# Expert slot positions computed from the combined routing mask with first-tile work started early, and earlier release of the attention region to the expert weight stream

A Trainium2 kernel in raw Bass, reviewed for correctness before it was run.

## The reference

~~~python
import math
import jax, jax.numpy as jnp
from jax import lax
import numpy as np
D_MODEL = 1024
BATCH = 1
SEQ = 256
DEPTH = 1
NSA_HEADS = 8
NSA_KV_GROUPS = 2
NSA_HPG = NSA_HEADS // NSA_KV_GROUPS
NSA_HEAD_DIM = 64
CMP_BLOCK = 32
CMP_STRIDE = 16
CMP_HIDDEN = 256
SLC_BLOCK = 64
SLC_TOPK = 16
WINDOW = 512
Q_BLOCK = 128
GDN_HEADS = 4
GDN_HEAD_DIM = 128
GDN_CONV = 4
GDN_CHUNK = 64
N_EXPERTS = 32
TOP_K = 4
D_EXPERT = 1024
SWIGLU_LIMIT = 7.0
SWIGLU_ALPHA = 1.702
MOE_ROW_BLOCK = 256
EPS = 1e-6
NEG = -1e30
NSA_WIDTH = NSA_HEADS * NSA_HEAD_DIM
NSA_KV_WIDTH = NSA_KV_GROUPS * NSA_HEAD_DIM
GDN_WIDTH = GDN_HEADS * GDN_HEAD_DIM
MIX_WIDTH = NSA_WIDTH + GDN_WIDTH
IN_SPLITS = (NSA_WIDTH, NSA_KV_WIDTH, NSA_KV_WIDTH, NSA_KV_WIDTH, NSA_KV_WIDTH, NSA_KV_WIDTH,
             NSA_KV_WIDTH, 3 * NSA_HEADS, 3 * GDN_WIDTH, GDN_WIDTH, GDN_HEADS, GDN_HEADS)
IN_WIDTH = sum(IN_SPLITS)
kernel_name = 'hybrid_nsa_gdn_moe_block'
def rms_norm(x, g):
    xf = x.astype(jnp.float32)
    y = xf * lax.rsqrt(jnp.mean(xf * xf, axis=-1, keepdims=True) + EPS)
    return (y * g.astype(jnp.float32)).astype(x.dtype)
def l2_norm(x):
    return x * lax.rsqrt(jnp.sum(x * x, axis=-1, keepdims=True) + EPS)
def masked_probs(s, mask):
    s = jnp.where(mask, s.astype(jnp.float32), NEG)
    m = jnp.max(s, axis=-1, keepdims=True)
    p = jnp.where(mask, jnp.exp(s - m), 0.0)
    return p / jnp.maximum(jnp.sum(p, axis=-1, keepdims=True), 1e-30)
def nsa_compress(u, pos, w1, b1, w2, b2):
    B, T = u.shape[:2]
    n_cmp = (T - CMP_BLOCK) // CMP_STRIDE + 1
    idx = jnp.arange(n_cmp)[:, None] * CMP_STRIDE + jnp.arange(CMP_BLOCK)[None, :]
    kv = u.reshape(B, T, NSA_KV_GROUPS, NSA_HEAD_DIM)
    blocks = kv[:, idx] + pos[:, None, :]
    blocks = blocks.transpose(0, 3, 1, 2, 4).reshape(B, NSA_KV_GROUPS, n_cmp, CMP_BLOCK * NSA_HEAD_DIM)
    hid = jax.nn.gelu(blocks @ w1 + b1)
    return hid @ w2 + b2
def nsa_mixer(u_q, u_kc, u_vc, u_ks, u_vs, u_kw, u_vw, u_gate, q_norm_g, kc_norm_g, ks_norm_g, kw_norm_g,
              ck_pos, ck_w1, ck_b1, ck_w2, ck_b2, cv_pos, cv_w1, cv_b1, cv_w2, cv_b2):
    B, T = u_q.shape[:2]
    G, HPG, DH = NSA_KV_GROUPS, NSA_HPG, NSA_HEAD_DIM
    n_slc = T // SLC_BLOCK
    n_top = min(SLC_TOPK, n_slc)
    q = rms_norm(u_q.reshape(B, T, G, HPG, DH), q_norm_g) * (DH ** -0.5)
    q = q.transpose(0, 2, 3, 1, 4)
    gate = jax.nn.sigmoid(u_gate.reshape(B, T, G, HPG, 3)).transpose(0, 2, 3, 1, 4)
    kc = rms_norm(nsa_compress(u_kc, ck_pos, ck_w1, ck_b1, ck_w2, ck_b2), kc_norm_g)
    vc = nsa_compress(u_vc, cv_pos, cv_w1, cv_b1, cv_w2, cv_b2)
    n_cmp = kc.shape[2]
    ks = rms_norm(u_ks.reshape(B, T, G, DH), ks_norm_g).transpose(0, 2, 1, 3).reshape(B, G, n_slc, SLC_BLOCK, DH)
    vs = u_vs.reshape(B, T, G, DH).transpose(0, 2, 1, 3).reshape(B, G, n_slc, SLC_BLOCK, DH)
    pad = ((0, 0), (0, 0), (WINDOW, 0), (0, 0))
    kw = jnp.pad(rms_norm(u_kw.reshape(B, T, G, DH), kw_norm_g).transpose(0, 2, 1, 3), pad)
    vw = jnp.pad(u_vw.reshape(B, T, G, DH).transpose(0, 2, 1, 3), pad)
    cmp_start = jnp.arange(n_cmp) * CMP_STRIDE
    cmp_end = cmp_start + CMP_BLOCK - 1
    slc_start = jnp.arange(n_slc) * SLC_BLOCK
    overlap = ((cmp_start[:, None] < slc_start[None, :] + SLC_BLOCK) &
               (cmp_start[:, None] + CMP_BLOCK > slc_start[None, :])).astype(jnp.float32)
    blk = jnp.arange(n_slc)
    bi = jnp.arange(B)[:, None, None, None]
    gi = jnp.arange(G)[None, :, None, None]
    def q_block(i):
        s0 = i * Q_BLOCK
        qb = lax.dynamic_slice_in_dim(q, s0, Q_BLOCK, axis=3)
        gb = lax.dynamic_slice_in_dim(gate, s0, Q_BLOCK, axis=3)
        t = s0 + jnp.arange(Q_BLOCK)
        sc = jnp.einsum('bghqd,bgcd->bghqc', qb, kc)
        pc = masked_probs(sc, cmp_end[None, :] <= t[:, None])
        oc = jnp.einsum('bghqc,bgcd->bghqd', pc.astype(vc.dtype), vc)
        imp = jnp.einsum('bghqc,cn->bgqn', pc, overlap)
        cur = t // SLC_BLOCK
        imp = jnp.where(slc_start[None, :] > t[:, None], NEG, imp)
        forced = (blk[None, :] == 0) | (blk[None, :] == cur[:, None]) | (blk[None, :] == cur[:, None] - 1)
        imp = jnp.where(forced, -NEG, imp)
        _, sel = lax.top_k(imp, n_top)
        ksel = ks[bi, gi, sel]
        vsel = vs[bi, gi, sel].reshape(B, G, Q_BLOCK, n_top * SLC_BLOCK, DH)
        pos = sel[..., None] * SLC_BLOCK + jnp.arange(SLC_BLOCK)
        smask = (pos <= t[None, None, :, None, None]).reshape(B, G, 1, Q_BLOCK, n_top * SLC_BLOCK)
        ss = jnp.einsum('bghqd,bgqnsd->bghqns', qb, ksel).reshape(B, G, HPG, Q_BLOCK, n_top * SLC_BLOCK)
        ps = masked_probs(ss, smask)
        osl = jnp.einsum('bghqk,bgqkd->bghqd', ps.astype(vsel.dtype), vsel)
        kwb = lax.dynamic_slice_in_dim(kw, s0, WINDOW + Q_BLOCK, axis=2)
        vwb = lax.dynamic_slice_in_dim(vw, s0, WINDOW + Q_BLOCK, axis=2)
        kpos = s0 - WINDOW + jnp.arange(WINDOW + Q_BLOCK)
        wmask = (kpos[None, :] <= t[:, None]) & (kpos[None, :] > t[:, None] - WINDOW) & (kpos[None, :] >= 0)
        sw = jnp.einsum('bghqd,bgkd->bghqk', qb, kwb)
        pw = masked_probs(sw, wmask)
        ow = jnp.einsum('bghqk,bgkd->bghqd', pw.astype(vwb.dtype), vwb)
        return gb[..., 0:1] * oc + gb[..., 1:2] * osl + gb[..., 2:3] * ow
    outs = lax.map(q_block, jnp.arange(T // Q_BLOCK))
    return outs.transpose(1, 0, 4, 2, 3, 5).reshape(B, T, NSA_WIDTH)
def causal_dwconv(x, w):
    k = w.shape[0]
    return lax.conv_general_dilated(x, w[:, None, :], window_strides=(1,), padding=[(k - 1, 0)],
                                    dimension_numbers=('NWC', 'WIO', 'NWC'), feature_group_count=x.shape[-1])
def chunk_gated_delta(q, k, v, g, beta):
    B, H, T, DK = q.shape
    DV = v.shape[-1]
    C = GDN_CHUNK
    N = T // C
    q = q.reshape(B, H, N, C, DK)
    k = k.reshape(B, H, N, C, DK)
    v = v.reshape(B, H, N, C, DV)
    g = jnp.cumsum(g.reshape(B, H, N, C), axis=-1)
    beta = beta.reshape(B, H, N, C)
    kb = k * beta[..., None]
    vb = v * beta[..., None]
    incl = jnp.tril(jnp.ones((C, C), bool))
    strict = jnp.tril(jnp.ones((C, C), bool), -1)
    decay = jnp.exp(jnp.where(incl, g[..., :, None] - g[..., None, :], -jnp.inf))
    lmat = jnp.where(strict, jnp.einsum('bhncd,bhnsd->bhncs', kb, k) * decay, 0.0)
    eye = jnp.broadcast_to(jnp.eye(C, dtype=q.dtype), lmat.shape)
    tinv = lax.linalg.triangular_solve(eye + lmat, eye, left_side=True, lower=True, unit_diagonal=True)
    u = jnp.einsum('bhncs,bhnse->bhnce', tinv, vb)
    w = jnp.einsum('bhncs,bhnsd->bhncd', tinv, kb * jnp.exp(g)[..., None])
    qk = jnp.where(incl, jnp.einsum('bhncd,bhnsd->bhncs', q, k) * decay, 0.0)
    qg = q * jnp.exp(g)[..., None]
    kd = k * jnp.exp(g[..., -1:] - g)[..., None]
    gl = jnp.exp(g[..., -1])
    def step(S, xs):
        qg_i, kd_i, u_i, w_i, qk_i, gl_i = xs
        v_new = u_i - jnp.einsum('bhcd,bhde->bhce', w_i, S)
        o_i = jnp.einsum('bhcd,bhde->bhce', qg_i, S) + jnp.einsum('bhcs,bhse->bhce', qk_i, v_new)
        S = S * gl_i[..., None, None] + jnp.einsum('bhcd,bhce->bhde', kd_i, v_new)
        return S, o_i
    xs = (jnp.moveaxis(qg, 2, 0), jnp.moveaxis(kd, 2, 0), jnp.moveaxis(u, 2, 0),
          jnp.moveaxis(w, 2, 0), jnp.moveaxis(qk, 2, 0), jnp.moveaxis(gl, 2, 0))
    s0 = jnp.zeros((B, H, DK, DV), jnp.float32)
    _, o = lax.scan(step, s0, xs)
    return jnp.moveaxis(o, 0, 2).reshape(B, H, T, DV)
def gdn_mixer(u_qkv, u_z, u_a, u_b, conv_w, a_log, dt_bias, out_norm_g):
    B, T = u_qkv.shape[:2]
    H, D = GDN_HEADS, GDN_HEAD_DIM
    qkv = jax.nn.silu(causal_dwconv(u_qkv, conv_w)).astype(jnp.float32)
    q, k, v = jnp.split(qkv, 3, axis=-1)
    q, k, v = (a.reshape(B, T, H, D).transpose(0, 2, 1, 3) for a in (q, k, v))
    q = l2_norm(q) * (D ** -0.5)
    k = l2_norm(k)
    beta = jax.nn.sigmoid(u_b.astype(jnp.float32)).transpose(0, 2, 1)
    g = (-jnp.exp(a_log.astype(jnp.float32)) *
         jax.nn.softplus(u_a.astype(jnp.float32) + dt_bias.astype(jnp.float32))).transpose(0, 2, 1)
    o = chunk_gated_delta(q, k, v, g, beta).transpose(0, 2, 1, 3)
    o = rms_norm(o, out_norm_g) * jax.nn.silu(u_z.astype(jnp.float32).reshape(B, T, H, D))
    return o.reshape(B, T, GDN_WIDTH).astype(u_qkv.dtype)
def expert_ffn(xb, wg, bg, wu, bu, wd, bd):
    gate = jnp.minimum(xb @ wg + bg, SWIGLU_LIMIT)
    up = jnp.clip(xb @ wu + bu, -SWIGLU_LIMIT, SWIGLU_LIMIT)
    glu = gate * jax.nn.sigmoid(gate * SWIGLU_ALPHA)
    return ((up + 1.0) * glu) @ wd + bd
def moe_ffn(h, w_router, b_router, w_gate, b_gate, w_up, b_up, w_down, b_down):
    N, D = h.shape
    R = MOE_ROW_BLOCK
    logits = (h @ w_router + b_router).astype(jnp.float32)
    top_val, top_idx = lax.top_k(logits, TOP_K)
    gates = jax.nn.softmax(top_val, axis=-1)
    nk = N * TOP_K
    flat_e = top_idx.reshape(-1)
    order = jnp.argsort(flat_e)
    e_sorted = flat_e[order]
    tok_sorted = order // TOP_K
    gate_sorted = gates.reshape(-1)[order]
    counts = jnp.bincount(flat_e, length=N_EXPERTS)
    starts = jnp.cumsum(counts) - counts
    pcounts = (counts + R - 1) // R * R
    pends = jnp.cumsum(pcounts)
    pstarts = pends - pcounts
    dest = pstarts[e_sorted] + jnp.arange(nk) - starts[e_sorted]
    n_rows = (nk + R - 1) // R * R + N_EXPERTS * R
    n_blocks = n_rows // R
    row_tok = jnp.zeros((n_rows,), jnp.int32).at[dest].set(tok_sorted.astype(jnp.int32))
    row_gate = jnp.zeros((n_rows,), jnp.float32).at[dest].set(gate_sorted)
    blk_e = jnp.minimum(jnp.searchsorted(pends, jnp.arange(n_blocks) * R, side='right'), N_EXPERTS - 1)
    xs = h[row_tok].reshape(n_blocks, R, D)
    def run(args):
        xb, e = args
        return expert_ffn(xb, w_gate[e], b_gate[e], w_up[e], b_up[e], w_down[e], b_down[e])
    ys = lax.map(run, (xs, blk_e)).reshape(n_rows, D)
    ys = ys * row_gate[:, None].astype(ys.dtype)
    return jnp.zeros((N, D), h.dtype).at[row_tok].add(ys)
def setup_inputs(seed: int = 0) -> dict:
    key = jax.random.key(seed)
    keys = iter(list(jax.random.split(key, 64)))
    def normal(shape, scale):
        return jax.random.normal(next(keys), shape, jnp.float32) * scale
    def gain(shape):
        return 1.0 + normal(shape, 0.02)
    L, D, DH = DEPTH, D_MODEL, NSA_HEAD_DIM
    flat = CMP_BLOCK * DH
    dt = jnp.exp(jax.random.uniform(next(keys), (L, GDN_HEADS), jnp.float32, math.log(1e-3), math.log(1e-1)))
    a_log = jnp.log(jax.random.uniform(next(keys), (L, GDN_HEADS), jnp.float32, 1.0, 16.0))
    return {
        'x': normal((BATCH, SEQ, D), 1.0),
        'attn_norm_g': gain((L, D)),
        'w_in': normal((L, D, IN_WIDTH), D ** -0.5),
        'nsa_q_norm_g': gain((L, DH)),
        'nsa_kc_norm_g': gain((L, DH)),
        'nsa_ks_norm_g': gain((L, DH)),
        'nsa_kw_norm_g': gain((L, DH)),
        'cmp_k_pos': normal((L, CMP_BLOCK, DH), 0.1),
        'cmp_k_w1': normal((L, flat, CMP_HIDDEN), flat ** -0.5),
        'cmp_k_b1': normal((L, CMP_HIDDEN), 0.01),
        'cmp_k_w2': normal((L, CMP_HIDDEN, DH), CMP_HIDDEN ** -0.5),
        'cmp_k_b2': normal((L, DH), 0.01),
        'cmp_v_pos': normal((L, CMP_BLOCK, DH), 0.1),
        'cmp_v_w1': normal((L, flat, CMP_HIDDEN), flat ** -0.5),
        'cmp_v_b1': normal((L, CMP_HIDDEN), 0.01),
        'cmp_v_w2': normal((L, CMP_HIDDEN, DH), CMP_HIDDEN ** -0.5),
        'cmp_v_b2': normal((L, DH), 0.01),
        'nsa_out_norm_g': gain((L, NSA_WIDTH)),
        'gdn_conv_w': normal((L, GDN_CONV, 3 * GDN_WIDTH), GDN_CONV ** -0.5),
        'gdn_a_log': a_log,
        'gdn_dt_bias': dt + jnp.log(-jnp.expm1(-dt)),
        'gdn_out_norm_g': gain((L, GDN_HEAD_DIM)),
        'w_out': normal((L, MIX_WIDTH, D), MIX_WIDTH ** -0.5),
        'ffn_norm_g': gain((L, D)),
        'router_w': normal((L, D, N_EXPERTS), D ** -0.5),
        'router_b': normal((L, N_EXPERTS), 0.01),
        'exp_w_gate': normal((L, N_EXPERTS, D, D_EXPERT), D ** -0.5),
        'exp_b_gate': normal((L, N_EXPERTS, D_EXPERT), 0.01),
        'exp_w_up': normal((L, N_EXPERTS, D, D_EXPERT), D ** -0.5),
        'exp_b_up': normal((L, N_EXPERTS, D_EXPERT), 0.01),
        'exp_w_down': normal((L, N_EXPERTS, D_EXPERT, D), D_EXPERT ** -0.5),
        'exp_b_down': normal((L, N_EXPERTS, D), 0.01),
    }
def reference(x, attn_norm_g, w_in, nsa_q_norm_g, nsa_kc_norm_g, nsa_ks_norm_g, nsa_kw_norm_g,
              cmp_k_pos, cmp_k_w1, cmp_k_b1, cmp_k_w2, cmp_k_b2,
              cmp_v_pos, cmp_v_w1, cmp_v_b1, cmp_v_w2, cmp_v_b2,
              nsa_out_norm_g, gdn_conv_w, gdn_a_log, gdn_dt_bias, gdn_out_norm_g, w_out,
              ffn_norm_g, router_w, router_b, exp_w_gate, exp_b_gate, exp_w_up, exp_b_up,
              exp_w_down, exp_b_down):
    B, T, D = x.shape
    splits = [int(s) for s in np.cumsum(IN_SPLITS)[:-1]]
    for l in range(DEPTH):
        h = rms_norm(x, attn_norm_g[l])
        u = h @ w_in[l]
        (u_q, u_kc, u_vc, u_ks, u_vs, u_kw, u_vw, u_gate,
         u_qkv, u_z, u_a, u_b) = jnp.split(u, splits, axis=-1)
        o_nsa = nsa_mixer(u_q, u_kc, u_vc, u_ks, u_vs, u_kw, u_vw, u_gate,
                          nsa_q_norm_g[l], nsa_kc_norm_g[l], nsa_ks_norm_g[l], nsa_kw_norm_g[l],
                          cmp_k_pos[l], cmp_k_w1[l], cmp_k_b1[l], cmp_k_w2[l], cmp_k_b2[l],
                          cmp_v_pos[l], cmp_v_w1[l], cmp_v_b1[l], cmp_v_w2[l], cmp_v_b2[l])
        o_nsa = rms_norm(o_nsa, nsa_out_norm_g[l])
        o_gdn = gdn_mixer(u_qkv, u_z, u_a, u_b, gdn_conv_w[l], gdn_a_log[l], gdn_dt_bias[l], gdn_out_norm_g[l])
        x = x + jnp.concatenate([o_nsa, o_gdn], axis=-1) @ w_out[l]
        h = rms_norm(x, ffn_norm_g[l])
        y = moe_ffn(h.reshape(B * T, D), router_w[l], router_b[l], exp_w_gate[l], exp_b_gate[l],
                    exp_w_up[l], exp_b_up[l], exp_w_down[l], exp_b_down[l])
        x = x + y.reshape(B, T, D)
    return x
_drawn_inputs = setup_inputs
def setup_inputs(seed=0):
    import zlib
    import numpy as np
    out = dict(_drawn_inputs(seed))
    spreads = {}
    factors = {'nsa_q_norm_g': 2.773,
     'nsa_kc_norm_g': 18.996,
     'nsa_ks_norm_g': 2.676,
     'nsa_kw_norm_g': 5.609,
     'cmp_k_b1': 5.755,
     'cmp_k_b2': 37.003,
     'gdn_out_norm_g': 12.6,
     'exp_b_gate': 30.189,
     'exp_b_up': 29.943,
     'exp_b_down': 29.556,
     'cmp_v_b1': 6.129,
     'cmp_v_b2': 6.952,
     'nsa_out_norm_g': 9.609,
     'router_b': 2.729,
     'ffn_norm_g': 3.165}
    for name, (base, spread) in spreads.items():
        noise = np.random.default_rng([zlib.crc32(name.encode()), seed]).standard_normal(out[name].shape)
        drawn = base * np.exp(spread * noise) if base else spread * noise
        out[name] = __import__('jax').numpy.asarray(drawn.astype(out[name].dtype))
    for name, factor in factors.items():
        out[name] = (out[name] * factor).astype(out[name].dtype)
    return out
~~~

## The kernel before

This version passed the check below.

Parts that the change does not touch are left out, as marked.

~~~python
from contextlib import ExitStack
import concourse.bass as bass
from concourse import mybir
F32 = mybir.dt.float32
I32 = mybir.dt.int32
ACT = mybir.ActivationFunctionType
ALU = mybir.AluOpType
AX = mybir.AxisListType
P = 128
SEQ = 256
D = 1024
T2 = SEQ // P
KC = D // P
EPS = 1e-6
BIG = 1e30
DH = 64
NE = 32
CAP = 64
ROUNDS = SEQ // CAP
FRONT_SLOTS = 4
SLOTS = 10
PAIRS = NE // 2
QUADS = NE // 4
CHUNKS = 24
HD = 128
LEVELS = 7
NCMP = 15
C_ID = 0
C_IO = C_ID + P
C_ONE = C_IO + CAP
C_TRI = C_ONE + P
C_STR = C_TRI + P
C_CM = C_STR + P
C_DM = C_CM + 2 * P
C_LV = C_DM + P
C_M0 = C_LV + (LEVELS - 1) * P
C_CA = C_M0 + P
C_CX = C_CA + 2 * 16
C_END = C_CX + 2 * 16
V_CONV = 0
V_OUTG = 48
V_POS = 52
V_FG = 84
V_END = 92
B_G12 = 0
B_KCG = B_G12 + 12 * DH
B_GDN = B_KCG + DH
B_RB = B_GDN + HD
B_AL = B_RB + NE
B_DT = B_AL + 4
B_END = B_DT + 4
B_B1 = 0
B_B2 = B_B1 + 256
B_CEND = B_B2 + 2 * DH
SLABS = ["c", "b", "a", "q1", "q0", "q2", "z", "w1k", "w1v", "wo_nsa", "wo_gdn"]
PIECES = {"c": 2, "wo_nsa": 2}
QKV = [2, 3, 0, 1, 4, 5]
LAST_USER = {("qkv", 1): "q0", ("qkv", 3): "q1", ("qkv", 5): "q2", ("uc", 1): "c", ("ub", 1): "b", ("ua", 1): "a",
             ("uz", 1): "z", ("hid",): "w1v", ("yg", 1, 1): "wo_gdn", ("yn", 1, 1): "wo_nsa",
             ("s1",): "qk_turned", ("yn", 1, 0): "attention", ("o", 1): "scan", ("oT", 1): "inverse",
             ("lg", 1): "turned_input", ("pos",): "tables"}
REGIONS = {"qk_turned": 4, "attention": 5, "inverse": 6, "scan": 7, "turned_input": 8, "tables": 9}
EXPERT_RING = [3, 0, 4, 5, 7, 1, 6, 2]
ONCE = [8, 9]
def slab_plan():
    uses, landed, plan = [0] * SLOTS, [0] * SLOTS, {}
    for i, name in enumerate(SLABS):
        s = i % FRONT_SLOTS
        landed[s] += 16 * PIECES.get(name, 1)
        plan[name] = (s, landed[s], uses[s])
        uses[s] += 1
    for name, s in REGIONS.items():
        plan[name] = (s, 0, 0)
        uses[s] += 1
    return plan, uses, landed
def expert_plan(uses, landed):
    uses, landed, out = list(uses), list(landed), []
    n = len(EXPERT_RING)
    order = EXPERT_RING + ONCE + [EXPERT_RING[q % n] for q in range(n, 2 * CHUNKS - len(ONCE))]
    for s in order:
        landed[s] += 16
        out.append((s, uses[s], landed[s]))
        uses[s] += 1
    return out[:CHUNKS], out[CHUNKS:]
def attn_steps():
    return [(t, b, g) for t in range(T2) for b in range(2) for g in range(2)]
PROJ = [("qkv", i) for i in QKV[1:]] + [("uz", t) for t in range(T2)]
def pe_front_order():
    j = [("hT", t, i) for t in range(T2) for i in range(2)]
    j += [("uc", t) for t in range(T2)] + [("vecT",)] + [("ub", t) for t in range(T2)]
    j += [("ua", 0), ("gc",), ("gb", 0), ("gb", 1), ("ua", 1)] + [("qkv", QKV[0]), ("qT", 0), ("kT", 0)]
    for i, (t, b, g) in enumerate(attn_steps()):
        if i == 3:
            j += [("nat", 0, 1), ("nat", 1, 1), ("qT", 1), ("kT", 1)]
        elif i == 5:
            j += [("xT", 0, 1), ("xT", 1, 1), ("kk", 0), ("kk", 1), ("nat", 0, 0), ("nat", 1, 0)]
        elif i == 6:
            j += [("cmpT",)]
        elif i == 7:
            j += [("xT", 0, 0), ("xT", 1, 0), ("qk", 0), ("qk", 1), ("nat", 0, 2), ("nat", 1, 2), ("T0", 0), ("T0", 1)]
        if (b, g) == (0, 0):
            j += [("OT", t)]
        j += [("s", t, b, g, k) for k in range(2)]
        if i > 0:
            tt, bb, gg = attn_steps()[i - 1]
            j += [("pT", tt, bb, gg, s) for s in range(tt + 1)]
        if i < len(PROJ):
            j += [PROJ[i]]
    j += [("hid",), ("P", 1, 0), ("P", 1, 1), ("pT", 1, 1, 1, 0), ("pT", 1, 1, 1, 1)]
    fill = {1: [], 2: [("hidT",)], 3: [("cmp2",)], 4: [("kcT",)], 5: [], 6: [("pcT", 0)]}
    for lv in range(1, LEVELS):
# ... lines 112 to 116 left out
        if lv == 4:
            j += [("sc", 0), ("sc", 1)]
    j += [("uv",), ("wT",), ("pcT", 1), ("s1",), ("o", 0), ("v1",), ("ss", 0), ("yn", 0, 0), ("ss", 1), ("oT", 0), ("yn", 0, 1),
          ("o", 1), ("yn", 1, 0), ("yn", 1, 1), ("yg", 0, 0), ("oT", 1), ("yg", 0, 1),
          ("yg", 1, 0), ("x2T", 0, 0), ("x2T", 0, 1), ("yg", 1, 1), ("lg", 0), ("x2T", 1, 0), ("x2T", 1, 1), ("lg", 1), ("pos",)]
    return j
def bank_plan():
# ... lines 124 to 133 left out
def hybrid_block(nc, a, out):
# ... lines 135 to 143 left out
    with ctx:
        def sb(name, cols, dt=F32):
            return ctx.enter_context(nc.sbuf_tensor(name, [P, cols], dt))
        sems = {}
        def sem(name):
            if name not in sems:
                sems[name] = ctx.enter_context(nc.semaphore(name))
# ... lines 151 to 159 left out
        late[9] = tables[:, C_ONE:]
        cst = tables[:, 0:C_END]
        bc = tables[:, C_END:C_END + B_END]
        rw = tables[:, C_END + B_END:C_END + B_END + KC * NE]
        vnew_ = tables[:, C_ONE + 3072:]
        assert C_END + B_END + KC * NE <= C_ONE + 3072
        st = sb("st", 664)
        cnt_i = sb("cnt_i", 1, I32)
        def at(name, lo, n):
            return ring[:, REGIONS[name] * 4096 + lo:REGIONS[name] * 4096 + lo + n]
        rD = at("qk_turned", 0, 3072)
        kgd = at("qk_turned", 3072, 1024)
        attn = at("attention", 0, 3072)
        bst = at("attention", 3072, 1024)
        rC = at("inverse", 0, 12 * (SEQ + 3))
        vT = at("inverse", 3108, V_END)
        bcc = at("inverse", 3200, B_CEND)
        w2 = at("inverse", 3840, 4 * DH)
        vn = at("scan", 0, 1024)
        dec = at("scan", 1024, 1024)
        scan = at("scan", 2048, 1536)
        vec = at("scan", 2048, P)
        gain = nsa[:, 3904:4928]
        gain2 = nsa[:, 0:1024]
        ident = cst[:, C_ID:C_ID + P]
        ones = cst[:, C_ONE:C_ONE + P]
        xt = x[:, :].rearrange("p (t d) -> p t d", t=T2)
        h = rA[:, :].rearrange("p (t d) -> p t d", t=T2)
# ... lines 188 to 281 left out
        ps = [ctx.enter_context(nc.psum_tensor(f"bank{b}", [P, 512], F32)) for b in range(8)]
# ... lines 283 to 323 left out
        def _(sp):
# ... lines 325 to 355 left out
            sp.dma_start(xt[:, 1, :], xi[1]).then_inc(sem("x1_landed"), 16)
            sp.dma_start(cst[:, 0:C_ONE], a["const_table"][:, 0:C_ONE]).then_inc(sem("ident_landed"), 16)
            load("c")
            row(B_DT, 4, "gdn_dt_bias")
            row(B_AL, 4, "gdn_a_log")
            load("b")
            sp.dma_start(cst[:, C_ONE:], a["const_table"][:, C_ONE:]).then_inc(sem("const_landed"), 16)
            sp.dma_start(vec[V_CONV:V_CONV + 48, :],
                         a["gdn_conv_w"][0].rearrange("j (m p) -> (j m) p", p=P)).then_inc(sem("vec_landed"), 16)
# ... lines 365 to 389 left out
            for i, nm in enumerate(("exp_b_gate", "exp_b_down", "exp_b_up")):
                sp.dma_start(btab[NE * i:NE * (i + 1), :], a[nm][0]).then_inc(sem("btab_landed"), 16)
            for name in SLABS[5:]:
                load(name)
            full(sp, ("hidT",))
            sp.dma_start(gain2, a["ffn_norm_g"][0].partition_broadcast(P)).then_inc(sem("gain2_landed"), 16)
            def quad(it, ip, first=False):
                for q in range(CHUNKS):
                    s, uses, _ = chunk(it, q, first)
# ... lines 399 to 421 left out
        def _(pe):
            order = iter(pe_front_order())
            def take(job):
                nxt = next(order)
                assert nxt == job, (nxt, job)
# ... lines 427 to 521 left out
            def values(p):
                t, b, _ = steps[2 * p]
                for s in range(t + 1):
                    for g in range(2):
                        copied(pe, ("pT", t, b, g, s))
                        vals = (ub[:, s, 384 + DH * g:384 + DH * (g + 1)], uc[:, s, DH * g:DH * (g + 1)])[b]
                        m = pe.matmul(ps[6 + t][64 * g:64 * g + 64, :], vals, pT(t, g)[:, s, :],
                                      start=((b, s) == (0, 0)), stop=False, skip_group_check=True)
                m.then_inc(sem("pT_used"), 1)
            def cmp_hidden():
# ... lines 532 to 534 left out
                pe.wait_ge(landed[sv], vv)
                o = take(("hid",))
                for j in range(8):
                    for hf in range(2):
                        for v, s in ((0, sk), (1, sv)):
                            row = 64 * v + 32 * hf
                            m = pe.matmul(o[row:row + 32, 0:256], two_heads(cx[:, v, 8 * hf + j]),
                                          ringv(s).rearrange("p (j n) -> p j n", j=16)[:, 8 * hf + j, :],
                                          start=(j == 0), stop=(j == 7), skip_group_check=True)
                            if (v, hf, j) == (0, 1, 7):
                                m.then_inc(freed[sk], 1)
                done(m, ("hid",))
            turn_nsa(0)
            for i, (t, b, g) in enumerate(steps):
                if i == 3:
                    turn_nat(1)
# ... lines 551 to 555 left out
                elif i == 6:
                    o = take(("cmpT",))
                    for v in range(2):
                        for tt in range(T2):
# ... lines 560 to 569 left out
                if (b, g) == (0, 0):
                    take(("OT", t))
                    copied(pe, ("qT", t)), copied(pe, ("kT", t))
                for k in range(2):
                    o = take(("s", t, b, g, k))
                    n = P * (t + 1)
                    m = pe.matmul(o[:, 0:2 * n], qT[:, 2 * g + k, t * P:(t + 1) * P], kbd[:, b, g, :, 0:n],
                                  start=True, stop=True)
                    done(m, ("s", t, b, g, k))
                if i > 0:
                    turn_weights(i - 1)
                if i < len(PROJ):
                    name, j = PROJ[i]
                    if name == "qkv":
# ... lines 584 to 593 left out
            for t in range(T2):
                level_input(1, t)
            turn_weights(len(steps) - 1)
            def cmp_hidden_turned():
                pe.wait_ge(sem("hid_ready"), 1)
                o = take(("hidT",))
                for j in range(2):
                    m = pe.transpose(o[:, j * P:(j + 1) * P], hid[:, j * P:(j + 1) * P], ident)
                done(m, ("hidT",))
            def cmp_output():
                copied(pe, ("hidT",))
                pe.wait_ge(sem("w2_landed"), 32)
                o = take(("cmp2",))
                for v in range(2):
                    for j in range(2):
# ... lines 609 to 611 left out
            def cmp_keys_turned():
                pe.wait_ge(sem("kcn_ready"), 1)
                o = take(("kcT",))
                done(pe.transpose(o[0:64, 0:64], kcn[0:64, :], ident[0:64, 0:64]), ("kcT",))
            def cmp_scores(t):
                copied(pe, ("kcT",))
                o = take(("sc", t))
                for k in range(4):
                    m = pe.matmul(o[:, 32 * k:32 * k + 32], qT[:, k, t * P:(t + 1) * P], kcb[:, k // 2, :, :],
                                  start=True, stop=True)
                done(m, ("sc", t))
            def cmp_weights(t):
                pe.wait_ge(sem("pc_ready"), t + 1)
                o = take(("pcT", t))
                for k in range(4):
                    m = pe.transpose(o[0:64, k * P:(k + 1) * P], two_heads(pc[:, k, :, :]), ident)
                done(m, ("pcT", t))
            def cmp_values(t):
                copied(pe, ("pcT", t))
                pe.wait_ge(sem("vc_ready"), 1)
                done(pe.matmul(ps[6 + t][:, :], vcb[0:64, :], pcT[0:64, :], start=False, stop=True,
                               skip_group_check=True), ("OT", t))
            for lv in range(1, LEVELS):
                if lv > 1:
                    for t in range(T2):
                        level_input(lv, t)
                        turn4(("UT", lv - 1, t), lambda hd: invT[t][:, hd, :])
                if lv == 2:
                    cmp_hidden_turned()
                elif lv == 3:
                    cmp_output()
                elif lv == 4:
                    cmp_keys_turned()
                elif lv == 6:
                    cmp_weights(0)
                for t in range(T2):
                    copied(pe, ("P", lv, t))
                    if lv > 1:
                        copied(pe, ("UT", lv - 1, t))
                    if lv < LEVELS - 1:
                        heads(("TP", lv, t), [invU[t]], [invP[t]])
                    else:
                        heads(("PU", lv, t), [invP[t]], [invU[t]])
                if lv == 1:
                    values(len(steps) // 2 - 1)
                elif lv == 4:
                    cmp_scores(0)
                    cmp_scores(1)
            def token_norm(t):
                copied(pe, ("OT", t))
                o = take(("ss", t))
                for k in range(4):
                    m = pe.matmul(o[:, 0:1], osq[:, t, k, :], ones[:, 0:1], start=(k == 0), stop=(k == 3))
                done(m, ("ss", t))
            def project(name, t, n):
                lo, sl = {"yg": (4, "wo_gdn"), "yn": (0, "wo_nsa")}[name]
                s, val, _ = slab[sl]
                w = ringv(s).rearrange("p (k n) -> p k n", k=4)
                pe.wait_ge(landed[s], val)
                if lo:
                    copied(pe, ("oT", t))
                else:
                    pe.wait_ge(sem("mixn_ready"), t + 1)
                o = take((name, t, n))
                for k in range(4):
                    m = pe.matmul(o[:, :], mixT[:, lo + k, t * P:(t + 1) * P], w[:, k, n * 512:(n + 1) * 512],
                                  start=(k == 0), stop=(k == 3))
                done(m, (name, t, n))
            def turn_gdn(t):
                pe.wait_ge(sem("og_ready"), t + 1)
                turn4(("oT", t), lambda hd: og[:, t, hd, :])
            def turn_x2(t, i):
                copied(pe, ("yg", t, i)), copied(pe, ("yn", t, i))
                turn4(("x2T", t, i), lambda c: xt[:, t, (4 * i + c) * P:(4 * i + c + 1) * P])
            def router(t):
                pe.wait_ge(sem("rw_ready"), 1)
                copied(pe, ("x2T", t, 0)), copied(pe, ("x2T", t, 1))
                o = take(("lg", t))
                for c in range(KC):
                    m = pe.matmul(o[:, 0:NE], x2T[:, c, t * P:(t + 1) * P], rw[:, c * NE:(c + 1) * NE],
                                  start=(c == 0), stop=(c == KC - 1))
                done(m, ("lg", t))
            copied(pe, ("PU", LEVELS - 1, 0))
            copied(pe, ("nat", 0, 2))
            heads(("uv",), [invU[0]], [v4[:, 0]])
            copied(pe, ("PU", LEVELS - 1, 1))
            pe.wait_ge(sem("kgd_ready"), 1)
            heads(("wT",), [kg], [invU[1]])
            cmp_values(0)
            cmp_weights(1)
            copied(pe, ("uv",))
            pe.wait_ge(sem("qg_ready"), 1)
            heads(("s1",), [kd], [vnew[:, 0]])
            heads(("o", 0), [qkm4[:, 0]], [vnew[:, 0]])
            cmp_values(1)
            copied(pe, ("s1",)), copied(pe, ("wT",)), copied(pe, ("nat", 1, 2))
            heads(("v1",), [invU[1], nwT], [v4[:, 1], S1])
            token_norm(0)
            project("yn", 0, 0)
            token_norm(1)
            turn_gdn(0)
            project("yn", 0, 1)
            copied(pe, ("v1",))
            heads(("o", 1), [qg, qkm4[:, 1]], [S1, vnew[:, 1]])
            project("yn", 1, 0)
            project("yn", 1, 1)
            project("yg", 0, 0)
            turn_gdn(1)
            project("yg", 0, 1)
            project("yg", 1, 0)
            turn_x2(0, 0)
            turn_x2(0, 1)
            project("yg", 1, 1)
            router(0)
            turn_x2(1, 0)
            turn_x2(1, 1)
            router(1)
            pe.wait_ge(sem("mask_ready"), T2)
            o = take(("pos",))
            strict = cst[:, C_STR:C_STR + P]
            for places, terms in ((0, ((strict, gt_, 0), (strict, eq_, 0))),
                                  (NE, ((ones, gt_, 0), (ones, eq_, 0), (strict, gt_, 1), (strict, eq_, 1))),
                                  (2 * NE, ((ones, gt_, 0), (ones, eq_, 0), (ones, gt_, 1), (ones, eq_, 1)))):
                for i, (rows, of, t) in enumerate(terms):
                    m = pe.matmul(o[:, places:places + NE], rows, of[:, t, :], start=(i == 0), stop=(i == len(terms) - 1))
            done(m, ("pos",))
            def banks_out(*bs):
                for b in bs:
                    pe.wait_ge(bank_read[b], max(n for bb, n in bank.values() if bb == b) + 1)
            banks_out(2, 3)
            pe.wait_ge(sem("h2_ready"), T2)
            pe.wait_ge(sem("btab_landed"), 48)
            pe.wait_ge(sem("btab_ready"), 1)
            def gather(buf, m, first=False):
                pe.wait_ge(sem("sel_ready"), m + 1)
                if not first:
                    pe.wait_ge(sem("hg_read"), m)
                for t in range(T2):
                    for hf in range(2):
                        i = pe.matmul(bA[64 * hf:64 * hf + 64, :], m_sel[buf][:, t, :], h2[:, t, 512 * hf:512 * hf + 512],
                                      start=(t == 0), stop=(t == 1), skip_group_check=True)
                i.then_inc(sem("gathered"), 1)
            def turn_rows(m, first=False):
                pe.wait_ge(sem("hg_read"), m + 1)
                if not first:
                    pe.wait_ge(sem("eT_read"), m)
                for j in range(4):
                    i = pe.transpose(bT1[:, j * P:(j + 1) * P], m_hg[:, j * P:(j + 1) * P], ident)
                i.then_inc(sem("rows_turned"), 1)
            def bias(o, buf, w):
                for fh in range(2):
                    pe.matmul(o[64 * fh:64 * fh + 64, :], m_eb[buf][:, w, :], btab[:, 512 * fh:512 * fh + 512],
                              start=True, stop=False, skip_group_check=True)
            def stream(o, quad, q0, lhs, first):
                for q in (q0, q0 + 1):
                    s, _, val = chunk(quad, q, first)
                    pe.wait_ge(landed[s], val)
                    w = ringv(s).rearrange("p (c f) -> p c f", c=4)
                    for c in range(4):
                        cc = (q - q0) * 4 + c
                        lt = lhs[:, (cc % 4) * P + (cc // 4) * CAP:(cc % 4) * P + (cc // 4) * CAP + CAP]
                        for fh in range(2):
                            i = pe.matmul(o[64 * fh:64 * fh + 64, :], lt, w[:, c, 512 * fh:512 * fh + 512],
                                          start=False, stop=(cc == 7), skip_group_check=True)
                            if fh == 1 and c == 3:
                                i.then_inc(freed[s], 1)
                return i
            def pair(r, quad, half, first=False):
                it = quad * 2 + half
                q0 = 12 * half
                for par in range(2):
                    n = it * 2 + par
                    m = n + r
                    pe.wait_ge(sem("eb_ready"), m + 1)
                    for w, o in enumerate((bG, bU)):
                        bias(o, par, w)
                        if w == 0:
# ... lines 789 to 805 left out
                pe.wait_ge(sem("eT_read"), it * 2 + (r + 3))
                for hf, y_ready in enumerate(("y0_read", "y1_read")):
                    pe.wait_ge(sem(y_ready), it * 2 + 2)
                    for t in range(T2):
                        pe.matmul(scatter_bank[hf][t][:, :], m_selwT[:, t, :], m_y[:, 512 * hf:512 * hf + 512],
                                  start=True, stop=True).then_inc(sem("scattered"), 1)
            gather(0, 0, first=True)
            turn_rows(0, first=True)
            banks_out(0, 1, 4, 5, 6, 7)
            for half in range(2):
                pair(0, 0, half, first=True)
            with pe.Fori(1, QUADS) as ip:
                for half in range(2):
# ... lines 819 to 821 left out
            with pe.Fori(1, ROUNDS) as r:
                with pe.If(most > r * CAP):
                    gather(0, r * (NE + 1))
                    turn_rows(r * (NE + 1))
                    with pe.Fori(0, QUADS) as ip:
                        for half in range(2):
                            pair(r, r * QUADS + ip, half)
        @block.scalar
        def _(act):
# ... lines 831 to 1015 left out
            act_(lg, lg, ACT.Exp).then_inc(sem("lge_ready"), 1)
            def rows_out(m, first=False):
                act.wait_ge(sem("gathered"), m + 1)
                if not first:
                    act.wait_ge(sem("rows_turned"), m)
                copy(m_hg, bA[:, :]).then_inc(sem("hg_read"), 1)
            def turned_out(buf, m):
                act.wait_ge(sem("rows_turned"), m + 1)
                copy(m_hT[buf], bT1[:, :]).then_inc(sem("eT_read"), 1)
            def pair(r, quad, half, first=False):
                it = quad * 2 + half
                for par in range(2):
# ... lines 1028 to 1057 left out
        def _(pool):
# ... lines 1059 to 1063 left out
            G = nc.gpsimd
# ... lines 1065 to 1128 left out
        def _(dve):
            nchain = [0]
            V = nc.vector
# ... lines 1132 to 1143 left out
            def rstd(ap, n, wait, sqrt, name=None):
                link_as(V.tensor_scalar(ap, ap, 1.0 / n, EPS, ALU.mult, ALU.add), wait)
                dve.wait_ge(sem(sqrt), told[wait])
                if name:
# ... lines 1148 to 1265 left out
            nsa_norm(1)
            for i in range(len(steps)):
                if i == 5:
                    for t in range(T2):
# ... lines 1270 to 1284 left out
                elif i == 6:
                    l2_scale(0)
                    for t in range(T2):
                        m0 = vnew[:, t]
                        link(V.tensor_tensor(m0, bst4[:, t], bcast(cst[:, C_M0:C_M0 + P].unsqueeze(1), [P, 4, P]), ALU.mult))
                        link_as(V.tensor_tensor(invU[t], bcast(ident.unsqueeze(1), [P, 4, P]), m0, ALU.subtract), "U_ready")
                step_weights(i)
            def cmp_scores(t):
                ov = full(dve, ("sc", t))[:, 0:128].rearrange("p (h c) -> p h c", h=8)
                link_read(V.scalar_tensor_tensor(out=smc[t], in0=ov, scalar=DH ** -0.5,
                                                 in1=bcast(cst[:, C_CA + 16 * t:C_CA + 16 * t + 16].unsqueeze(1), [P, 8, 16]),
                                                 op0=ALU.mult, op1=ALU.add), ("sc", t))
                link(V.tensor_reduce(mc, smc[t], AX.X, ALU.max))
                link_as(V.tensor_tensor(smc[t], smc[t], bcast(mc.unsqueeze(2), [P, 8, 16]), ALU.subtract), "smc_ready")
            def cmp_weights(t):
                dve.wait_ge(sem("ec_ready"), t + 1)
                link(V.tensor_tensor(smc[t], smc[t], bcast(cst[:, C_CX + 16 * t:C_CX + 16 * t + 16].unsqueeze(1), [P, 8, 16]),
                                     ALU.mult))
                link(V.tensor_reduce(dc, smc[t], AX.X, ALU.add))
                link(V.tensor_scalar(dc, dc, 1e-30, None, ALU.max))
                link(V.reciprocal(dc, dc))
# ... lines 1306 to 1312 left out
            for lv in range(1, LEVELS):
                if lv == 1:
                    o = full(dve, ("hid",))
                    for v in range(2):
                        r0 = 64 * v
                        link(V.tensor_tensor(hid[r0:r0 + 32, :], o[r0:r0 + 32, 0:256], bcc[r0:r0 + 32, B_B1:B_B1 + 256],
                                             ALU.add))
                    for v in range(2):
                        r0 = 64 * v
                        ins = V.tensor_tensor(hid[r0:r0 + 32, :], hid[r0:r0 + 32, :], o[r0 + 32:r0 + 64, 0:256], ALU.add)
                    link_read(ins, ("hid",))
                elif lv == 5:
# ... lines 1325 to 1337 left out
                elif lv == 3:
                    o = full(dve, ("cmp2",))
                    link_read(V.tensor_tensor(kv2[0:64, :], o[0:64, 0:128], bcc[0:64, B_B2:B_B2 + 128], ALU.add), ("cmp2",))
                    link(V.tensor_tensor(kcn[0:64, :], kv2[0:64, 0:64], kv2[0:64, 0:64], ALU.mult))
                    link(V.tensor_reduce(ssk[0:64, :], kcn[0:64, :], AX.X, ALU.add))
                    rstd(ssk[0:64, :], DH, "ssk_ready", "sqk_ready")
                    link_as(V.scalar_tensor_tensor(out=kcn[0:64, :], in0=kv2[0:64, 0:64], scalar=ssk[0:64, :],
                                                   in1=bc[0:64, B_KCG:B_KCG + DH], op0=ALU.mult, op1=ALU.mult), "kcn_ready")
                    for g in range(2):
                        ins = V.tensor_copy(vcb[32 * g:32 * g + 32, 64 * g:64 * g + 64], kv2[32 * g:32 * g + 32, 64:128])
                    link_as(ins, "vc_ready")
            def new_values(t, job):
                ov = h4(full(dve, job)[:, :])
                link_read(V.tensor_tensor(vnew[:, t], ov, bcast(sc32[:, t, 28:32].unsqueeze(2), [P, 4, HD]), ALU.mult), job)
            def nsa_rstd(t):
                o = full(dve, ("ss", t))
                link_read(V.tensor_copy(rsn[:, t:t + 1], o[:, 0:1]), ("ss", t))
                rstd(rsn[:, t:t + 1], 512, "rsn_ready", "rsn_sqrt")
            def gdn_squares(t):
                copied(dve, ("o", t))
                link(V.tensor_tensor(osc[:, t], og[:, t], og[:, t], ALU.mult))
                link(V.tensor_reduce(sso[:, t, :], osc[:, t], AX.X, ALU.add))
            def gdn_out(t):
                rstd(sso[:, t, :], HD, "sso_ready", "sqo_ready")
                link(V.tensor_tensor(og[:, t], og[:, t], bcast(sso[:, t, :].unsqueeze(2), [P, 4, HD]), ALU.mult))
                dve.wait_ge(sem("z_ready"), t + 1)
                link_as(V.tensor_tensor(og[:, t], og[:, t], z[:, t], ALU.mult), "og_ready")
            def add_nsa(t, n):
                o = full(dve, ("yn", t, n))
                xs = xt[:, t, n * 512:(n + 1) * 512]
                link_read(V.scalar_tensor_tensor(out=xs, in0=o[:, :], scalar=rsn[:, t:t + 1], in1=xs,
                                                 op0=ALU.mult, op1=ALU.add), ("yn", t, n))
            def add_gdn(t, n):
                o = full(dve, ("yg", t, n))
                xs = xt[:, t, n * 512:(n + 1) * 512]
                link_read(V.tensor_tensor(xs, xs, o[:, :], ALU.add), ("yg", t, n))
            def second_rstd(t):
                dve.wait_ge(sem("ssx2_ready"), t + 1)
                rstd(ssx2[:, t:t + 1], D, "msx2_ready", "rms2_ready", "rstd2_ready")
            def logits(t):
                o = full(dve, ("lg", t))
                link_read(V.scalar_tensor_tensor(out=lg[:, t, :], in0=o[:, 0:NE], scalar=ssx2[:, t:t + 1],
                                                 in1=bc[:, B_RB:B_RB + NE], op0=ALU.mult, op1=ALU.add), ("lg", t))
            def choose(t):
                link(V.max(m8[:, t, :], lg[:, t, :]))
                thr = bcast(m8[:, t, 3:4], [P, NE])
                V.tensor_tensor(eq_[:, t, :], lg[:, t, :], thr, ALU.is_equal)
                link(V.tensor_tensor(gt_[:, t, :], lg[:, t, :], thr, ALU.is_gt))
                link(V.tensor_reduce(need[:, t:t + 1], gt_[:, t, :], AX.X, ALU.add))
                link(V.tensor_tensor_scan(cum[:, t, :], ones[:, 0:NE], eq_[:, t, :], need[:, t:t + 1], ALU.mult, ALU.add))
                link_as(V.scalar_tensor_tensor(out=eq_[:, t, :], in0=cum[:, t, :], scalar=4.0, in1=eq_[:, t, :],
                                               op0=ALU.is_le, op1=ALU.mult), "mask_ready")
                link(V.tensor_tensor(chosen[:, t, :], gt_[:, t, :], eq_[:, t, :], ALU.add))
            new_values(0, ("uv",))
            gdn_squares(0)
            new_values(1, ("v1",))
            gdn_out(0)
            nsa_rstd(0)
            add_nsa(0, 0)
            nsa_rstd(1)
            add_nsa(0, 1)
            gdn_squares(1)
            gdn_out(1)
            add_nsa(1, 0)
            add_nsa(1, 1)
            add_gdn(0, 0)
            add_gdn(0, 1)
            add_gdn(1, 0)
            second_rstd(0)
            add_gdn(1, 1)
            link(V.memset(posm, 0.0))
            link(V.memset(gates, 0.0))
            logits(0)
            choose(0)
            second_rstd(1)
            logits(1)
            choose(1)
            link_as(V.tensor_tensor(lg, lg, bcast(m8[:, :, 0:1], [P, T2, NE]), ALU.subtract), "lgm_ready")
            o = full(dve, ("pos",))
            link(V.scalar_tensor_tensor(out=posm[:, :, 0:NE], in0=o[:, 0:64].rearrange("p (t n) -> p t n", t=T2),
                                        scalar=1.0, in1=chosen, op0=ALU.add, op1=ALU.mult))
            iota = cst[:, C_IO:C_IO + CAP]
            def select(buf, e):
                for t in range(T2):
                    ins = V.tensor_scalar(m_sel[buf][:, t, :], iota, posm[:, t, bass.ds(e, 1)], None, ALU.is_equal)
                ins.then_inc(sem("sel_ready"), 1)
                V.tensor_copy(m_eb[buf][:, 0, :], bcast(ident[:, bass.ds(e, 1)], [P, CAP]))
                V.tensor_copy(m_eb[buf][:, 2, :], bcast(cst[:, bass.ds(e + (C_ID + NE), 1)], [P, CAP]))
                V.tensor_copy(m_eb[buf][:, 1, :], bcast(cst[:, bass.ds(e + (C_ID + 2 * NE), 1)], [P, CAP]))\
                    .then_inc(sem("eb_ready"), 1)
            def pair(r, quad, ip, half, first=False):
                it = quad * 2 + half
                e0 = ip * 4 + 2 * half
                for par in range(2):
                    n = it * 2 + par
# ... lines 1433 to 1447 left out
                    dve.wait_ge(sem("up_read"), n + 1)
                    V.scalar_tensor_tensor(out=m_act, in0=m_uc, scalar=1.0, in1=m_gs, op0=ALU.add, op1=ALU.mult)\
                        .then_inc(sem("act_ready"), 1)
                    used(dve, quad, 12 * half + 6 * par + 5, first)
                    V.tensor_copy(m_y[64 * par:64 * par + 64, 512:1024], bD[64:128, :]).then_inc(sem("y1_read"), 1)
                for hf in range(2):
                    for t in range(T2):
                        dve.wait_ge(sem("scattered"), it * 4 + (2 * hf + t + 1))
                        xs = xt[:, t, 512 * hf:512 * hf + 512]
                        V.tensor_tensor(xs, xs, scatter_bank[hf][t][:, :], ALU.add).then_inc(sem("added"), 1)
                dve.wait_ge(sem("added"), it * 4 + 4)
            select(0, 0)
            link_read(V.tensor_reduce(cmax, full(dve, ("pos",))[:, 64:96], AX.X, ALU.max), ("pos",))
            link_as(V.tensor_copy(cnt_i[:, :], cmax), "counts_ready")
            dve.wait_ge(sem("lge_ready"), 1)
            link(V.tensor_tensor(lg, lg, chosen, ALU.mult))
            link(V.tensor_reduce(gsum, lg, AX.X, ALU.add))
            link(V.reciprocal(gsum, gsum))
            link(V.tensor_tensor(gates[:, :, 0:NE], lg, bcast(gsum.unsqueeze(2), [P, T2, NE]), ALU.mult))
            for half in range(2):
                pair(0, 0, 0, half, first=True)
            with dve.Fori(1, QUADS) as ip:
                for half in range(2):
                    pair(0, ip, ip, half)
            most = dve.value_load(cnt_i[0:1, 0:1], min_val=0, max_val=SEQ)
            with dve.Fori(1, ROUNDS) as r:
                with dve.If(most > r * CAP):
                    dve.wait_ge(sem("out_written"), (r + 3) * 16)
                    dve.wait_ge(sem("gathered"), r * (NE + 1))
                    V.tensor_scalar(posm, posm, float(-CAP), None, ALU.add).then_inc(sem("shifted"), 1)
                    dve.wait_ge(sem("shifted"), r)
                    select(0, 0)
# ... lines 1480 to 1484 left out
NBC = 12
_INS = ['x', 'attn_norm_g', 'w_in', 'nsa_q_norm_g', 'nsa_kc_norm_g', 'nsa_ks_norm_g', 'nsa_kw_norm_g',
# ... lines 1487 to 1490 left out
def const_table():
# ... lines 1492 to 1496 left out
    c[:, C_TRI:C_TRI + P] = i <= j
    c[:, C_STR:C_STR + P] = i < j
    c[:, C_CM + P:C_CM + 2 * P] = np.where(j <= i, 0.0, -BIG)
    c[:, C_DM:C_DM + P] = np.where(i <= j, 0.0, -BIG)
# ... lines 1501 to 1511 left out
def kernel(**inputs):
# ... lines 1513 to 1515 left out
    from concourse.bass_utils import run_bass_kernel_spmd as _run
    nc = _bacc.Bacc("TRN2", target_bir_lowering=False, num_devices=1)
    arrays, aps = {}, {}
    for name in _INS + ["const_table"]:
        v = const_table() if name == "const_table" else _np.ascontiguousarray(inputs[name])
        arrays[f"in_{name}_dram"] = v
        aps[name] = nc.dram_tensor(f"in_{name}_dram", v.shape, _mybir.dt.from_np(v.dtype), kind="ExternalInput").ap()
    out = nc.dram_tensor("out_0_dram", (1, SEQ, D), _mybir.dt.from_np(_np.dtype("float32")), kind="ExternalOutput").ap()
# ... lines 1524 to 1527 left out
~~~

## The change

The change shortens the path from router to experts. Position counts now use `chosen` (the sum of `gt_` and `eq_`), which cuts ten small matmuls to five. The three that need only token tile 0 are issued as soon as its mask is ready, while the Vector engine still works on tile 1. The ring slot holding the attention data is also released at `("ss", 1)` instead of `("yn", 1, 0)`, with a `mixn_ready` wait added to `token_norm`, so that expert weights can start loading earlier.

~~~diff
--- before.py
+++ after.py
@@ -56,9 +56,9 @@
 PIECES = {"c": 2, "wo_nsa": 2}
 QKV = [2, 3, 0, 1, 4, 5]
 LAST_USER = {("qkv", 1): "q0", ("qkv", 3): "q1", ("qkv", 5): "q2", ("uc", 1): "c", ("ub", 1): "b", ("ua", 1): "a",
              ("uz", 1): "z", ("hid",): "w1v", ("yg", 1, 1): "wo_gdn", ("yn", 1, 1): "wo_nsa",
-             ("s1",): "qk_turned", ("yn", 1, 0): "attention", ("o", 1): "scan", ("oT", 1): "inverse",
+             ("s1",): "qk_turned", ("ss", 1): "attention", ("o", 1): "scan", ("oT", 1): "inverse",
              ("lg", 1): "turned_input", ("pos",): "tables"}
 REGIONS = {"qk_turned": 4, "attention": 5, "inverse": 6, "scan": 7, "turned_input": 8, "tables": 9}
 EXPERT_RING = [3, 0, 4, 5, 7, 1, 6, 2]
 ONCE = [8, 9]
@@ -657,8 +657,9 @@
                 elif lv == 4:
                     cmp_scores(0)
                     cmp_scores(1)
             def token_norm(t):
+                pe.wait_ge(sem("mixn_ready"), t + 1)
                 copied(pe, ("OT", t))
                 o = take(("ss", t))
                 for k in range(4):
                     m = pe.matmul(o[:, 0:1], osq[:, t, k, :], ones[:, 0:1], start=(k == 0), stop=(k == 3))
@@ -725,16 +726,17 @@
             router(0)
             turn_x2(1, 0)
             turn_x2(1, 1)
             router(1)
+            strict = cst[:, C_STR:C_STR + P]
+            pe.wait_ge(sem("mask_ready"), 1)
+            o = take(("pos",))
+            pe.matmul(o[:, 0:NE], strict, chosen[:, 0, :], start=True, stop=True)
+            pe.matmul(o[:, NE:2 * NE], ones, chosen[:, 0, :], start=True, stop=False, skip_group_check=True)
+            pe.matmul(o[:, 2 * NE:3 * NE], ones, chosen[:, 0, :], start=True, stop=False, skip_group_check=True)
             pe.wait_ge(sem("mask_ready"), T2)
-            o = take(("pos",))
-            strict = cst[:, C_STR:C_STR + P]
-            for places, terms in ((0, ((strict, gt_, 0), (strict, eq_, 0))),
-                                  (NE, ((ones, gt_, 0), (ones, eq_, 0), (strict, gt_, 1), (strict, eq_, 1))),
-                                  (2 * NE, ((ones, gt_, 0), (ones, eq_, 0), (ones, gt_, 1), (ones, eq_, 1)))):
-                for i, (rows, of, t) in enumerate(terms):
-                    m = pe.matmul(o[:, places:places + NE], rows, of[:, t, :], start=(i == 0), stop=(i == len(terms) - 1))
+            pe.matmul(o[:, NE:2 * NE], strict, chosen[:, 1, :], start=False, stop=True, skip_group_check=True)
+            m = pe.matmul(o[:, 2 * NE:3 * NE], ones, chosen[:, 1, :], start=False, stop=True, skip_group_check=True)
             done(m, ("pos",))
             def banks_out(*bs):
                 for b in bs:
                     pe.wait_ge(bank_read[b], max(n for bb, n in bank.values() if bb == b) + 1)
@@ -1384,11 +1386,11 @@
                 V.tensor_tensor(eq_[:, t, :], lg[:, t, :], thr, ALU.is_equal)
                 link(V.tensor_tensor(gt_[:, t, :], lg[:, t, :], thr, ALU.is_gt))
                 link(V.tensor_reduce(need[:, t:t + 1], gt_[:, t, :], AX.X, ALU.add))
                 link(V.tensor_tensor_scan(cum[:, t, :], ones[:, 0:NE], eq_[:, t, :], need[:, t:t + 1], ALU.mult, ALU.add))
-                link_as(V.scalar_tensor_tensor(out=eq_[:, t, :], in0=cum[:, t, :], scalar=4.0, in1=eq_[:, t, :],
-                                               op0=ALU.is_le, op1=ALU.mult), "mask_ready")
-                link(V.tensor_tensor(chosen[:, t, :], gt_[:, t, :], eq_[:, t, :], ALU.add))
+                link(V.scalar_tensor_tensor(out=eq_[:, t, :], in0=cum[:, t, :], scalar=4.0, in1=eq_[:, t, :],
+                                            op0=ALU.is_le, op1=ALU.mult))
+                link_as(V.tensor_tensor(chosen[:, t, :], gt_[:, t, :], eq_[:, t, :], ALU.add), "mask_ready")
             new_values(0, ("uv",))
             gdn_squares(0)
             new_values(1, ("v1",))
             gdn_out(0)
~~~

## The check

The check is the build for the chip, then a run in the instruction-level simulator with its race detector on. The run must end, and the outputs must be finite and agree with the reference within bounds. The ways it can end:

A. it passes
B. a data race: two accesses to the same memory (SBUF, PSUM or DRAM) that nothing orders, a PSUM bank conflict among them
C. a semaphore race: a wait that different increments can meet, or an increment or clear that is not ordered with a wait and can change what the wait sees
D. deadlock or hang: instructions wait on each other for ever, whether the build finds the cycle, the simulator stops, or the run times out
E. NaN or inf turns up in an output or on the way
F. wrong values: finite, but they differ from the reference by more than the check allows
G. a read of memory that was never written or still holds another tile's data, or an access out of bounds
H. the build refuses the kernel: no space, an operand or instruction that the hardware rules do not allow, or a check of the builder such as low-precision accumulation
I. the chip stops the program with an error

## The review, before the run

**Mask hand-off.** `mask_ready` now sits on the `chosen` add, one instruction after `eq_`, and `link` orders that add after the `eq_` update. PE waits for 1 before reading `chosen[:, 0, :]` and for `T2` = 2 before `chosen[:, 1, :]`. Two `choose` calls give two increments, so the counts match. Nothing visible rewrites `chosen` later. Safe.

**Algebra.** Since `chosen = gt_ + eq_`, the intended sums equal the old ones. They are small integers, exact in fp32.

**Taking the bank earlier.** `take(("pos",))` still follows `("lg", 1)` in PE order. The plan still makes it wait for the bank's previous reader. `logits(1)` and `choose(1)` on DVE do not depend on `pos`, so the split wait forms no visible cycle. The only `done` is on the last matmul, and DVE reads through `full(dve, ("pos",))`. Safe.

**Attention region.** The old release at `("yn", 1, 0)` came after PE had waited for `mixn_ready` ≥ 2. The new wait in `token_norm(1)` keeps that order, and `osq` is last read by `("ss", 1)` itself. `mixT` cannot be in this region, because `yn(1,1)` and `yg` read it after the old release too. The remaining exposure is an operand used between `ss(1)` and `yn(1,0)`, such as `qg`, `S1` or `qkm4` for `("o", 1)`. Those views are not shown. The `scan` region is released at `("o", 1)`, which suggests that some of those operands live there. This is a moderate race suspicion.

**Deadlock.** PE now needs `mixn_ready` = 2 before `turn_gdn(0)` and `("o", 1)`. It would hang only if the producer of the second increment first waits for one of those. The natural producer order is right after `OT(1)`, which PE has already issued. The risk is small but not closed by a visible line.

**Accumulation in the `pos` bank: least trust.** All three column ranges share one bank and all four quadrants. The new order is:

1. `o[:, 0:NE]`, start and stop.
2. `o[:, NE:2 * NE]`, `start=True, stop=False`, holding the tile 0 totals.
3. `o[:, 2 * NE:3 * NE]`, `start=True, stop=False`.
4. `o[:, NE:2 * NE]`, `start=False`, adding `strict` over tile 1.
5. `o[:, 2 * NE:3 * NE]`, `start=False`.

The Trainium skill's page "PSUM — Partial Sum Buffer" says that a starting matmul clears the written-bits of the whole 2 KiB bank over the quadrants it writes, not just its own columns. Step 3 therefore clears the bits of columns 32 to 63 while that group is still open. Step 4 finds them clear and overwrites, so the tile 0 totals are lost. Step 5 still accumulates, because no start follows step 3. Range 0 was already complete, and its data is not erased.

The old loop finished each group before starting the next, so it was sound. Other interleaved groups in this kernel are split by partition: `cmp_hidden` uses 32-row quadrants, and `gather` and `bias` use 64-row halves. `skip_group_check=True` removes the check that guards against this, and no race is involved because all writes are on PE in order.

**Consequence.** Take an expert with 16 tokens in tile 0 and 14 in tile 1. Tile 1 should occupy places 17 to 30, but `posm[:, 1]` now gives 1 to 14. `m_sel` then matches two tokens per slot, `gather` sums their rows, and the expert output of the mixed row is scattered back to both. On average an expert gets 32 of the 1024 assignments, so almost every expert is hit. `cmax` comes from columns 64 to 95 and stays right, so round counts are normal and the run ends finite and wrong.

Chances: A 13%, B 10%, C 2%, D 6%, E 1%, F 64%, G 2%, H 2%, I 0%.

Forecast: F

## The result

The version gave wrong values.

~~~text
output 0 (1, 256, 1024): relative error 6.482e-01 (under 2e-2 is asked for); farthest at (0, 146, 403): 43.87816619873047 for 4.024950981140137
~~~

## The repair

A later version passed the same check. Against the failing version:

~~~diff
--- before.py
+++ after.py
@@ -725,20 +725,20 @@
             project("yg", 1, 1)
             router(0)
             turn_x2(1, 0)
             turn_x2(1, 1)
             router(1)
             strict = cst[:, C_STR:C_STR + P]
             pe.wait_ge(sem("mask_ready"), 1)
             o = take(("pos",))
             pe.matmul(o[:, 0:NE], strict, chosen[:, 0, :], start=True, stop=True)
-            pe.matmul(o[:, NE:2 * NE], ones, chosen[:, 0, :], start=True, stop=False, skip_group_check=True)
-            pe.matmul(o[:, 2 * NE:3 * NE], ones, chosen[:, 0, :], start=True, stop=False, skip_group_check=True)
+            pe.matmul(o[:, NE:3 * NE].rearrange("p (w n) -> p w n", w=2), ones,
+                      bcast(chosen[:, 0:1, :], [P, 2, NE]), start=True, stop=False, skip_group_check=True)
             pe.wait_ge(sem("mask_ready"), T2)
             pe.matmul(o[:, NE:2 * NE], strict, chosen[:, 1, :], start=False, stop=True, skip_group_check=True)
             m = pe.matmul(o[:, 2 * NE:3 * NE], ones, chosen[:, 1, :], start=False, stop=True, skip_group_check=True)
             done(m, ("pos",))
             def banks_out(*bs):
                 for b in bs:
                     pe.wait_ge(bank_read[b], max(n for bb, n in bank.values() if bb == b) + 1)
             banks_out(2, 3)
             pe.wait_ge(sem("h2_ready"), T2)
~~~

## Why

**The fault.** Three column ranges of `o`, the tile of job `("pos",)`, lie in one PSUM bank, and each matmul here writes all 128 partitions of it. The failing version opens two accumulation groups in that bank before it closes either:

`pe.matmul(o[:, NE:2 * NE], ones, chosen[:, 0, :], start=True, stop=False, skip_group_check=True)`
`pe.matmul(o[:, 2 * NE:3 * NE], ones, chosen[:, 0, :], start=True, stop=False, skip_group_check=True)`

A starting matmul clears the written-bits of its whole bank over the quadrants it writes, not only those of its own columns. It does not clear data.

1. The first line puts tile 0's totals per expert in columns 32 to 63 and sets their bits.
2. The second line clears every bit in the bank, then writes columns 64 to 95 and sets only theirs.
3. After the wait for `T2`, `pe.matmul(o[:, NE:2 * NE], strict, chosen[:, 1, :], start=False, ...)` finds the bits of columns 32 to 63 clear. It overwrites, so the tile 0 totals are lost.
4. The last matmul finds its bits set and adds. Columns 64 to 95 are right, and so is `cmax`.

**From the bank to the message.** `posm` takes columns 0 to 63 as two tiles of 32. Tile 1's places for each expert therefore start again from the first place instead of following tile 0's count. For an expert with 16 tokens in tile 0 and 14 in tile 1, tile 1 should hold places 17 to 30 and gets 1 to 14.

`select` then marks two tokens for one slot, `gather` adds their rows, and the expert's output on that sum is scattered to both tokens. With 256 tokens, 4 choices and 32 experts, an expert has 32 assignments on average, so clashes are common. That gives finite but wrong output over much of the result, which fits a relative error of 6.482e-01. The farthest token, 146, is in tile 1. Clashing tokens in tile 0 should be wrong as well, but the message does not report them separately.

**The repair.** The two starting lines become one matmul. Its output is `o[:, NE:3 * NE].rearrange("p (w n) -> p w n", w=2)` and its moving operand is `bcast(chosen[:, 0:1, :], [P, 2, NE])`. One start covers 64 columns, writes tile 0's totals into both halves and sets all their bits. No other start falls in that bank before the two later matmuls, so both add. This is a cure, since the sums themselves become right. It also takes one matmul fewer.

The earlier start on `o[:, 0:NE]` can stay. That range is finished before the next start clears its bits, and nothing adds to it afterwards.

**What has nothing to do with it.** The repair leaves the following as they were in the failing version, and the repaired version passes:

- the move of `mask_ready` to the `chosen` add;
- the use of `chosen` in place of `gt_` and `eq_`;
- the split waits for 1 and `T2`;
- the region release at `("ss", 1)`;
- the new `mixn_ready` wait in `token_norm`.

**What is not settled.** No run shows the `pos` bank itself or a single `posm` value. How much of the error comes from which expert is not shown.

## On a chip

The fault would give wrong numbers on the chip too, without any error. The Trainium skill's page "PSUM — Partial Sum Buffer" reports, as measured on trn2, that a second start in the same bank and quadrants makes the first open group's next matmul overwrite its partial sum. This kernel was not run on a chip.

## The review in hindsight

The review named the cause and the letter. The deciding step was to list the five matmuls in issue order with their start flags and ask which bits each start clears: "Step 3 therefore clears the bits of columns 32 to 63 while that group is still open." It then kept the three ranges apart: the first already finished, the second lost, the third sound. That also explained why the rounds stay right and the run ends.

The comparison with the old loop, which finished each group before the next start, showed why the same bank had worked before.

The review gave 10% to a race and 6% to a deadlock because of the earlier region release and the added `mixn_ready` wait. The repaired version keeps both and passes, so neither was a fault under this check. One statement goes further than what is shown: that `skip_group_check=True` "removes the check that guards against this" rests on the flag's name alone, and no run without the flag is shown.

## What to carry to other kernels

When a change reorders matmuls so that several accumulation groups are open at once, list every start in each PSUM bank and quadrant in issue order. No other start in the same bank and quadrant may fall between a group's first and last matmul, even if its columns are disjoint. The repair begins its two groups with one starting matmul that covers the columns of both; with that form too, check that no further start touches the bank and quadrants while the groups are open. A later start on other columns leaves the data of a complete range in place, because only the bits are cleared; check still that reads of that range are ordered with later matmuls in the same bank and quadrant.
